# A change to a kernel

A Trainium2 kernel in raw Bass. Each change is traced through the code before it is run; then its result is given, and at the end why.

## The inputs

From the reference program:

~~~python
D_MODEL = 1024
BATCH = 1
SEQ = 512
DEPTH = 1
DEC_BATCH = 8
DEC_SEQ = 4
PAST_LEN = 4096
PAGE_SIZE = 128
MIX_WIDTH = D_MODEL
HGRN_WIDTH = MIX_WIDTH // 2
HGRN_HEADS = 4
HGRN_HEAD_DIM = HGRN_WIDTH // HGRN_HEADS
HGRN_KEY_DIM = 128
HGRN_KEY_WIDTH = HGRN_HEADS * HGRN_KEY_DIM
CONV_DIM = MIX_WIDTH - HGRN_WIDTH
CONV_GROUPS = 8
CONV_K = 3
IN_SIZES = [HGRN_KEY_WIDTH, HGRN_KEY_WIDTH, HGRN_WIDTH, HGRN_WIDTH,
            CONV_DIM, CONV_DIM, CONV_DIM]
N_IN = sum(IN_SIZES)
N_EXPERTS = 16
N_EXPERT_GROUPS = 4
EXPERTS_PER_GROUP = N_EXPERTS // N_EXPERT_GROUPS
TOP_K = 2
EXPERT_FF = 512
CHUNK = 64
ALPHA = (2 * DEPTH) ** 0.25
BETA = (8 * DEPTH) ** -0.25
LN_EPS = 1e-5
RMS_EPS = 1e-6
kernel_name = "hgrn2_shortconv_parallel_moe_decoder_step"
_drawn_inputs = setup_inputs
def setup_inputs(seed: int = 0) -> dict:
    key = jax.random.key(seed)
    ks = jax.random.split(key, 20)
    nrm = jax.random.normal
    f32 = jnp.float32
    return {
        "x_prompt": nrm(ks[0], (BATCH, SEQ, D_MODEL), f32),
        "x_sample": nrm(ks[1], (DEC_BATCH, DEC_SEQ, D_MODEL), f32),
        "state_hgrn": 0.5 * nrm(ks[2], (DEPTH, DEC_BATCH, HGRN_HEADS, HGRN_KEY_DIM, HGRN_HEAD_DIM), f32),
        "state_conv": nrm(ks[3], (DEPTH, DEC_BATCH, CONV_K - 1, CONV_DIM), f32),
        "w_in": nrm(ks[4], (DEPTH, D_MODEL, N_IN), f32) * D_MODEL ** -0.5,
        "w_out": nrm(ks[5], (DEPTH, MIX_WIDTH, D_MODEL), f32) * (MIX_WIDTH ** -0.5 * BETA),
        "lower_bounds": nrm(ks[6], (DEPTH, HGRN_KEY_WIDTH), f32),
        "hgrn_norm_g": 1.0 + 0.02 * nrm(ks[7], (DEPTH, HGRN_WIDTH), f32),
        "conv_w": nrm(ks[8], (DEPTH, CONV_K, CONV_DIM), f32) * CONV_K ** -0.5,
        "conv_norm_g": 1.0 + 0.02 * nrm(ks[9], (DEPTH, CONV_DIM), f32),
        "ln1_g": 1.0 + 0.02 * nrm(ks[10], (DEPTH, D_MODEL), f32),
        "ln1_b": 0.02 * nrm(ks[11], (DEPTH, D_MODEL), f32),
        "ln2_g": 1.0 + 0.02 * nrm(ks[12], (DEPTH, D_MODEL), f32),
        "ln2_b": 0.02 * nrm(ks[13], (DEPTH, D_MODEL), f32),
        "w_router": nrm(ks[14], (D_MODEL, N_EXPERTS), f32) * D_MODEL ** -0.5,
        "router_bias": 0.01 * nrm(ks[15], (N_EXPERTS,), f32),
        "w_gate": nrm(ks[16], (DEPTH, N_EXPERTS, D_MODEL, EXPERT_FF), f32) * D_MODEL ** -0.5,
        "w_up": nrm(ks[17], (DEPTH, N_EXPERTS, D_MODEL, EXPERT_FF), f32) * D_MODEL ** -0.5,
        "w_down": nrm(ks[18], (DEPTH, N_EXPERTS, EXPERT_FF, D_MODEL), f32) * (EXPERT_FF ** -0.5 * BETA),
    }
def setup_inputs(seed=0):
    import zlib
    import numpy as np
    out = dict(_drawn_inputs(seed))
    spreads = {}
    factors = {'ln2_g': 8.329, 'ln2_b': 7.927, 'router_bias': 3.388, 'hgrn_norm_g': 4.1}
    for name, (base, spread) in spreads.items():
        noise = np.random.default_rng([zlib.crc32(name.encode()), seed]).standard_normal(out[name].shape)
        drawn = base * np.exp(spread * noise) if base else spread * noise
        out[name] = __import__('jax').numpy.asarray(drawn.astype(out[name].dtype))
    for name, factor in factors.items():
        out[name] = (out[name] * factor).astype(out[name].dtype)
    return out
~~~

## The kernel

This version passes the check below. Parts that the changes do not touch are left out, as marked.

~~~python
from contextlib import ExitStack
import numpy as np
import concourse.bass as bass
from concourse import mybir
F32 = mybir.dt.float32
F32R = mybir.dt.float32r
U8 = mybir.dt.uint8
I32 = mybir.dt.int32
U32 = mybir.dt.uint32
ALU = mybir.AluOpType
ACT = mybir.ActivationFunctionType
AX = mybir.AxisListType.X
P = 128
D = 1024
KT = D // P
SEQ, DB, DS = 512, 8, 4
NS = DB * DS
T = SEQ + NS
HT = T // 2
NTT = (T + P - 1) // P
H = 4
NC = SEQ // P
LEVELS = 7
SLEVELS = 2
CW = 256
N_IN = 3584
NCH = N_IN // CW
NWO = D // CW
# ... lines 29 to 36 left out
ORDER = [("f", 2), ("f", 3), ("q", 0), ("q", 1), ("v", 4), ("v", 5), ("gc", 10), ("gc", 11),
         ("cx", 12), ("cx", 13), ("gb", 8), ("gb", 9), ("g", 6), ("g", 7)]
TOKEN_MAJOR = ("v", "g")
def out_tiles():
    out = []
    for o, (kind, _) in enumerate(ORDER):
        out += [(kind, o, j) for j in range(NTT if kind in TOKEN_MAJOR else CW // P)]
# ... lines 44 to 48 left out
C_ID, C_TRI, C_ONE, C_SEL, C_RST, C_SM = 0, 128, 256, 384, 416, 416 + T
C_QM = C_SM + 90
C_IO = C_QM + DB * NS
C_N = C_IO + P
SM_E16, SM_G4, SM_VAL, SM_SEQ, SM_TOK, SM_BLK = 0, 16, 20, 25, 33, 38
def constants():
    p = np.arange(P)
    c = np.zeros((P, C_N), np.float32)
    c[:, C_ID:C_ID + P] = np.eye(P)
    c[:, C_TRI:C_TRI + P] = p[:, None] < p[None, :]
# ... lines 59 to 61 left out
    t = np.arange(T)
    c[:, C_RST:C_RST + T] = np.where(t < SEQ, t % P != 0, (t - SEQ) % DS != 0)
# ... lines 64 to 69 left out
    s[:, SM_VAL:SM_VAL + NTT] = (np.arange(NTT)[None, :] * P + p[:, None]) < T
# ... lines 71 to 78 left out
def build(nc, a):
    ctx = ExitStack()
    def sem(name):
        return ctx.enter_context(nc.semaphore(name))
    with ctx:
        x1_dram = nc.dram_tensor("x1_by_token", (T, D), F32, kind="Internal").ap()
# ... lines 85 to 87 left out
        RA = ctx.enter_context(nc.sbuf_tensor("RA", [P, 68 * 256], F32R))
# ... lines 89 to 92 left out
        bank = [ctx.enter_context(nc.psum_tensor(f"bank{i}", [P, 512], F32)) for i in range(8)]
        def fa(off, n):
            return FA[:, off:off + n]
        const = fa(0, C_N)
        ident, tri = const[:, C_ID:C_ID + P], const[:, C_TRI:C_TRI + P]
        ones = const[:, C_ONE:C_ONE + P]
        groups = const[:, C_SEL:C_SEL + 32].rearrange("p (j g) -> p j g", j=4)
        reset = const[:, C_RST:C_RST + T]
        groups_t = const[0:8, C_RST:C_RST + 4 * P].rearrange("p (j c) -> p j c", j=4)
        small = const[:, C_SM:C_SM + 90]
        o_small = C_N
        params = fa(o_small, 88)
# ... lines 105 to 108 left out
        K = 256
        raw = [fa(8 * K + 2048 * i, 2048) for i in range(6)]
        raw += [fa(68 * K, 2048), fa(68 * K + 2 * H * T, 2048)]
        s0 = fa(32 * K, 4096).rearrange("p (b h v) -> p b h v", b=DB, h=H)
        A0 = 48 * K
        xn = fa(A0, NTT * D).rearrange("p (t n) -> p t n", t=NTT)
# ... lines 115 to 117 left out
        heads = lambda off: fa(off, H * T).rearrange("p (h t) -> p h t", h=H)
        q, k, b = heads(Q0), heads(Q0 + H * T), heads(Q0 + 2 * H * T)
        Z0 = Q0 + 3 * H * T
        z = heads(Z0)
        yc = heads(Z0)
        E0 = Z0 + H * T
        ex = [heads(E0), heads(E0 + H * T)]
        AT0 = E0 + 2 * H * T
# ... lines 126 to 129 left out
        sq = heads(U0)
# ... lines 131 to 134 left out
        k_tok = fa(E0 + H * T, H * NC * P).rearrange("p (h c k) -> p h c k", h=H, c=NC)
        state = fa(E0, NC * H * P).rearrange("p (c h v) -> p c h v", c=NC, h=H)
        k_tok_s = fa(Q0 + H * T, 512).rearrange("p (h k) -> p h k", h=H)
        v_msk = fa(Q0 + H * T + 512, DB * P).rearrange("p (b v) -> p b v", b=DB)
        h_gain = fa(Q0 + H * T + 1536, 512)
        B0 = Q0 + 2 * H * T
# ... lines 141 to 143 left out
        r_conv = fa(B0 + 1024, T)[0:8, :]
        xr = fa(E0, NTT * D).rearrange("p (t n) -> p t n", t=NTT)
        ln = fa(Q0, 4 * D).rearrange("p (i n) -> p i n", i=4)
        x1T = [fa(U0, 2 * D).rearrange("p (k t) -> p k t", k=KT),
               fa(B0, 2 * D).rearrange("p (k t) -> p k t", k=KT),
               fa(Z0 + 1024, KT * NS).rearrange("p (k t) -> p k t", k=KT)]
# ... lines 150 to 152 left out
        lg = fa(Z0 + 1024 + KT * NS, T)[0:E, :]
        xg = [fa(56 * K, D), fa(60 * K, D)]
        wr = fa(Z0, KT * E).rearrange("p (k e) -> p k e", k=KT)
        silu_g, hbuf = fa(64 * K, 512), fa(66 * K, 512)
        ysb = [fa(U0, D), fa(U0 + D, D)]
        y_a, y_b = fa(8 * K, NTT * D).rearrange("p (t n) -> p t n", t=NTT), \
            fa(28 * K, NTT * D).rearrange("p (t n) -> p t n", t=NTT)
        split = [[RA[:, (8 * (2 * s + w)) * K:(8 * (2 * s + w) + 8) * K] for w in range(2)] for s in range(3)]
        xT = [RA[:, 32 * K + w * KT * T:32 * K + (w + 1) * KT * T].rearrange("p (k t) -> p k t", k=KT)
              for w in range(2)]
# ... lines 163 to 168 stand in the diff
        s_hi, s_lo, s_tile = sem("hi_done"), sem("lo_done"), sem("tile_made")
        s_eva, s_evd = sem("evacuated_by_act"), sem("evacuated_by_dve")
        s_xt, s_xh, s_xl = sem("x_transposed"), sem("xT_hi"), sem("xT_lo")
        s_pt, s_pp = sem("param_transposed"), sem("param_ready")
        s_zero, s_fill = sem("zero_tile"), sem("slots_filled")
        s_abs, s_lnf, s_b = sem("abs_z"), sem("ln1p"), sem("b_ready")
        s_d, s_e, s_z, s_p, s_pc = sem("exponent"), sem("decay"), sem("decayed_qk"), sem("pairs"), sem("pairs_used")
        s_ps = sem("sample_pairs_used")
# ... lines 177 to 214 left out
        act_tiles = [n for n, (kind, _, _) in enumerate(TILES) if kind not in BY_DVE]
        dve_tiles = [n for n, (kind, _, _) in enumerate(TILES) if kind in BY_DVE]
# ... lines 217 to 221 left out
        def tile_banks(n):
            return (bank[n % 4], None) if TILES[n][0] in TOKEN_MAJOR else (bank[n % 2], bank[2 + n % 2])
# ... lines 224 to 226 left out
        def tiles_of(o):
            return [n for n, t in enumerate(TILES) if t[1] == o]
        def halves(view, L, n):
            w = view[:, :, 0:n].rearrange("p h (n s l) -> p h n s l", s=2, l=L)
            return w[:, :, :, 0, :], w[:, :, :, 1, :], w[:, :, :, 0, L - 1:L]
        def conv_pieces(h, pb, ps):
# ... lines 233 to 238 stand in the diff
            return slice(tt * P, min((tt + 1) * P, T))
        NP_LEVELS = (LEVELS + 1) * H
        OV_ORDER = (0, 1, 4, 5, 2, 3)
        mv1 = rt[:, 8:8 + 2 * NTT].rearrange("p (t s) -> p t s", s=2)
        eps_rms, eps_ln = rt[:, 20:21], rt[:, 21:22]
        shift = rt[:, 128:128 + NTT]
# ... lines 245 to 250 left out
        R0 = Z0 + KT * E
# ... lines 252 to 294 left out
            return 6 * bi + j - 1
        def split_slot(bi, j):
            if isinstance(bi, int) and bi == 0:
                return {0: 0, 1: 1, 4: 2, 5: 1}[j]
            if isinstance(bi, int) and bi == E:
                return j - 2
# ... lines 301 to 324 stand in the diff
                if c == NCH:
                    sp.wait_ge(s_fill, 16)
                    sp.dma_start(s0, a["state_hgrn"][0].rearrange("b h k v -> k b h v")).then_inc(s_s0, 16)
            sp.wait_ge(s_cbo, 1)
            sp.dma_start(a["out_conv_prompt"][0, 0, :, :], cb_out[0:2, :]).then_inc(s_cbs, 16)
            sp.dma_start(a["out_conv_sample"][0].rearrange("b j n -> (b j) n"), cb_out[2:18, :]).then_inc(s_cbs, 16)
# ... lines 331 to 337 left out
            sp.dma_start(xr[:, 0:4, :], a["x_prompt"][0].rearrange("(t p) n -> p t n", p=P)).then_inc(s_xr, 16)
            sp.dma_start(xr[0:NS, 4, :], a["x_sample"].rearrange("b t n -> (b t) n")).then_inc(s_xr, 16)
            for i, name in enumerate(("ln1_g", "ln1_b")):
# ... lines 341 to 355 left out
            def load(n, src):
                slot, _ = raw_place(n)
                sp.dma_start(raw[slot], src).then_inc(m_raw[slot], 16)
# ... lines 359 to 368 left out
            sp.wait_ge(s_lo, NCH + NWO - 2)
            load(0, source(0, 0, None))
            sp.wait_ge(s_lo, NCH + NWO - 1)
            load(1, source(1, 0, None))
            sp.wait_ge(s_lo, NCH + NWO)
# ... lines 374 to 395 left out
            with sp.If(0 < n_over):
                with sp.Fori(0, NOV // RING) as i:
                    for r in range(RING):
                        v = RING * i + r
                        with sp.If(v < n_over):
                            e = sp.value_load(itab[0:1, bass.ds(v + 1, 1)], min_val=0, max_val=E - 1)
                            for o, j in enumerate(OV_ORDER):
# ... lines 403 to 418 left out
        def _(pool):
            nc.gpsimd.memset(fa(32 * K, D), 0.0).then_inc(s_zero, 1)
            pool.wait_ge(s_zero, 1)
            pool.wait_ge(s_xl, 2 * NTT)
            fill_src = fa(32 * K, D).unsqueeze(1).broadcast_to([P, NOV, D])
            pool.wait_ge(s_lo, 2)
            pool.dma_start(yg_dram[E * P:NBLK * P, :].rearrange("(b p) n -> p b n", p=P), fill_src).then_inc(s_fill, 16)
            def exponents(l):
                L, n = 1 << l, T if l < SLEVELS else SEQ
# ... lines 428 to 432 left out
                nc.gpsimd.tensor_tensor(dr, br, mb, ALU.subtract)
                nc.gpsimd.tensor_tensor(dl, mb, bl, ALU.subtract).then_inc(s_d, 1)
# ... lines 435 to 438 left out
            for (c0, c1, w) in ((0, SEQ, P), (SEQ, T, DS)):
                bv = b[:, :, c0:c1].rearrange("p h (c t) -> p h c t", t=w)
                dv = ex[0][:, :, c0:c1].rearrange("p h (c t) -> p h c t", t=w)
                last = nc.gpsimd.tensor_tensor(dv, bv[:, :, :, w - 1:w].broadcast_to(list(bv.shape)), bv, ALU.subtract)
# ... lines 443 to 445 left out
            seq_cols = const[:, C_QM:C_QM + DB * NS].rearrange("p (b t) -> p b t", b=DB)
            for h in range(H):
                last = nc.gpsimd.tensor_tensor(q_msk[:, h], q[:, h, SEQ:T].unsqueeze(1).broadcast_to([P, DB, NS]), seq_cols, ALU.mult)
            last.then_inc(s_qm, 1)
            pool.wait_ge(s_hg, 16)
            for o in (NCH - 2, NCH - 1):
                half = slice((o % 2) * CW, (o % 2) * CW + CW)
                pool.wait_ge(s_eva, act_tiles.index(tiles_of(o)[-1]) + 1)
                nc.gpsimd.tensor_tensor(sg[:, 0:4, half], sg[:, 0:4, half],
                                        h_gain[:, half].unsqueeze(1).broadcast_to([P, 4, CW]), ALU.mult)
# ... lines 456 to 473 left out
            for n, j in enumerate((0, 1, 4)):
                pool.wait_ge(m_hi, n + 1)
                sl = split[split_slot(0, j)]
                nc.gpsimd.tensor_tensor(sl[1], raw[n], sl[0].bitcast(F32), ALU.subtract).then_inc(m_lo, 1)
# ... lines 478 to 517 left out
            for tt in range(NTT):
                rows = NS if tt == NTT - 1 else P
                for n, dst in enumerate((y_a, y_b)):
# ... lines 521 to 526 left out
            for par in range(2):
                pool.wait_ge(m_st[par], 16 * (E // 2))
        @block.scalar
        def _(act):
            chain = [0]
            def link(ins):
# ... lines 533 to 553 stand in the diff
                    if kind in BY_DVE:
                        continue
                    act.wait_ge(s_tile, n + 1)
                    pb, ps = tile_banks(n)
                    if kind in TOKEN_MAJOR:
                        rows = P if j < 4 else NS
                        dst, func = (v_tok, ACT.Copy) if kind == "v" else (sg, ACT.Silu)
                        nc.scalar.activation(dst[0:rows, j, (o % 2) * CW:(o % 2) * CW + CW], pb[0:rows, 0:CW],
# ... lines 562 to 564 left out
                    cols = [(pb[:, 0:HT], slice(0, HT)), (ps[:, 0:HT], slice(HT, T))]
                    if kind == "f":
                        for src, c in cols:
                            nc.scalar.activation(z[:, h, c], src, ACT.Copy)
                        for src, c in cols:
                            last = nc.scalar.activation(k[:, h, c], src, ACT.Sigmoid, scale=-1.0)
                        last.then_inc(s_eva, 1)
                    elif kind == "gc":
                        for dst, src in conv_pieces(h, pb, ps):
                            last = nc.scalar.activation(dst, src, ACT.Copy)
                        last.then_inc(s_eva, 1)
                    else:
                        for src, c in cols:
                            last = nc.scalar.activation(q[:, h, c], src, ACT.Silu)
                        last.then_inc(s_eva, 1)
            for o in range(NCH + 1):
# ... lines 581 to 588 left out
                if 0 <= l < LEVELS:
                    act.wait_ge(s_d, l + 1)
                    n = T if l < SLEVELS else SEQ
                    nc.scalar.activation(ex[l % 2][:, :, 0:n], ex[l % 2][:, :, 0:n], ACT.Exp).then_inc(s_e, 1)
                if o == 9:
                    act.wait_ge(s_selt, 1)
                    act.wait_ge(s_b, H)
                    nc.scalar.activation(const[0:8, C_RST:C_RST + 4 * P], bank[7][0:8, :], ACT.Copy).then_inc(s_sel, 1)
                if o == NCH - 1:
# ... lines 598 to 602 left out
                    nc.scalar.activation(sq[:, :, :], yc[:, :, :], ACT.Square).then_inc(s_csq, 1)
                    act.wait_ge(s_cbt, 1)
                    nc.scalar.activation(cb_out[0:18, :], bank[7][0:18, :], ACT.Copy).then_inc(s_cbo, 1)
                if o == NCH:
                    for g in range(2):
                        act.wait_ge(s_cms, g + 1)
                        nc.scalar.activation(r_conv[:, g * HT:(g + 1) * HT], bank[6 + g][0:8, 0:HT], ACT.Sqrt,
                                             bias=eps_rms[0:8, :], scale=1.0 / 64).then_inc(s_crt, 1)
            evacuate(NCH - 1)
            for j in range(4):
                act.wait_ge(s_cf, 2 * j + 2)
                nc.scalar.activation(xT[0][:, 4 + j, :], yc[:, j, :], ACT.Copy).then_inc(s_ch, 1)
            hi(NCH + 1)
# ... lines 616 to 622 left out
            def o_hi(i):
# ... lines 624 to 626 left out
                nc.scalar.activation(xT[0][:, 0:4, tok(tt)], o_bank(tt)[:, 0:4 * rows].rearrange("p (h t) -> p h t", h=H),
                                     ACT.Copy).then_inc(s_oh_, 1)
# ... lines 629 to 639 left out
            hi(NCH + 2)
            hi(NCH + 3)
# ... lines 642 to 647 left out
            def copy_x1T(tt):
                n = P if tt < 4 else NS
                for hf in range(2):
                    m = 2 * tt + hf
                    act.wait_ge(s_1t, m + 1)
                    nc.scalar.activation(x1T[tt // 2][:, 4 * hf:4 * hf + 4, (tt % 2) * P:(tt % 2) * P + n],
                                         bank[1 + m % 4][:, 0:4 * n].rearrange("p (k t) -> p k t", k=4), ACT.Copy).then_inc(s_1c, 1)
# ... lines 655 to 660 left out
            for g in range(3):
                act.wait_ge(s_lgt, g + 1)
                n = 2 * P if g < 2 else NS
                last = nc.scalar.activation(lg[:, 2 * g * P:2 * g * P + n], bank[5 + g][0:E, 0:n], ACT.Copy)
# ... lines 665 to 667 left out
            for n, j in enumerate((0, 1, 4)):
                act.wait_ge(m_raw[n], 16)
                nc.scalar.activation(split[split_slot(0, j)][0], raw[n], ACT.Copy).then_inc(m_hi, 1)
            def mhi(bi, j, s=None, i=0):
# ... lines 672 to 676 left out
                nc.scalar.activation(split[split_slot(bi, j)][0], raw[place], ACT.Copy).then_inc(m_hi, 1)
            def x_hi(bi, par):
                for c in range(2):
                    act.wait_ge(m_t, bi + 1)
                    nc.scalar.activation(xgT[par][0][:, 4 * c:4 * c + 4, :], bank[c][:, :].rearrange("p (k t) -> p k t", k=4),
                                         ACT.Copy).then_inc(m_th, 1)
            def h_hi(bi):
                act.wait_ge(m_ht, bi + 1)
                nc.scalar.activation(hT[0][:, :, :], bank[4][:, :].rearrange("p (k t) -> p k t", k=4),
                                     ACT.Copy).then_inc(m_hh, 1)
# ... lines 687 to 691 left out
            def y_half(bi, par):
# ... lines 693 to 695 left out
                nc.scalar.activation(ysb[par][:, 0:512], bank[5][:, :], ACT.Copy).then_inc(m_ya, 1)
            def step(bi, par, s=None, i=0):
                first, last = isinstance(bi, int) and bi == 0, isinstance(bi, int) and bi == E - 1
                after = None if s is None else s + 1
                if not first:
# ... lines 701 to 703 left out
                if first:
# ... lines 705 to 709 left out
                if not last and not first:
# ... lines 711 to 713 left out
                if not first:
# ... lines 715 to 731 left out
            with act.If(0 < n_over):
                with act.Fori(0, NOV // RING) as i:
                    for r in range(RING):
                        v, par = RING * i + r, r % 2
                        with act.If(v < n_over):
                            x_hi(E + v, par)
                            for s in range(6):
# ... lines 739 to 743 left out
                                nc.scalar.activation(split[s % 3][0], raw[place], ACT.Copy).then_inc(m_hi, 1)
# ... lines 745 to 750 left out
                            nc.scalar.activation(ysb[par][:, 0:512], bank[5][:, :], ACT.Copy).then_inc(m_ya, 1)
# ... lines 752 to 758 left out
        def _(dve):
            tt_, ts_, stt = nc.vector.tensor_tensor, nc.vector.tensor_scalar, nc.vector.scalar_tensor_tensor
            chain = [0]
            def link(ins):
                chain[0] += 1
                ins.then_inc(s_dv, 1)
                dve.wait_ge(s_dv, chain[0])
# ... lines 766 to 782 stand in the diff
                    kind, _, j = TILES[n]
                    if kind not in BY_DVE:
                        continue
                    dve.wait_ge(s_tile, n + 1)
                    pb, ps = tile_banks(n)
                    h = 2 * (o % 2) + j
                    if kind == "cx":
                        if o == 8 and j == 0:
                            dve.wait_ge(s_eva, act_tiles.index(tiles_of(7)[1]) + 1)
                            dve.wait_ge(s_pp, 1)
                        us = u[:, h, 2 + SEQ:UW].rearrange("p (b t) -> p b t", b=DB)
                        link(nc.vector.memset(u[:, h, 0:2], 0.0))
                        for dst, src in conv_pieces(h, pb, ps):
                            last = tt_(dst, dst, src, ALU.mult)
                        last.then_inc(s_evd, 1)
                        link(nc.vector.tensor_copy(us[:, :, 0:2],
                                                   params[:, 20:84].rearrange("p (b j t) -> p b j t", b=DB, j=2)[:, :, :, h]))
                        dve.wait_ge(s_evd, dve_tiles.index(n) + 1)
                        yp, ys = yc[:, h, 0:SEQ], yc[:, h, SEQ:T].rearrange("p (b t) -> p b t", b=DB)
# ... lines 802 to 809 left out
                    else:
                        tt_(yc[:, h, 0:HT], yc[:, h, 0:HT], pb[:, 0:HT], ALU.mult)
                        tt_(yc[:, h, HT:T], yc[:, h, HT:T], ps[:, 0:HT], ALU.mult).then_inc(s_evd, 1)
            def decayed(l):
                L, n = 1 << l, T if l < SLEVELS else SEQ
# ... lines 815 to 820 left out
            def take_pairs(li):
                for h in range(H):
                    p = li * H + h
                    dve.wait_ge(s_p, p + 1)
                    src = bank[4 + p % 3][:, :].rearrange("p (c t) -> p c t", c=NC)
                    if li == 0:
                        tt_(att[:, h, :, :], src, ident.unsqueeze(1).broadcast_to([P, NC, P]), ALU.mult).then_inc(s_pc, 1)
                    else:
                        m = masks[:, (li - 1) * P:li * P].unsqueeze(1).broadcast_to([P, NC, P])
                        nc.vector.copy_predicated(att[:, h, :, :], m, src).then_inc(s_pc, 1)
                if li <= SLEVELS:
                    src = bank[7][0:NS, 0:H * NS].rearrange("p (h t) -> p h t", h=H)
                    if li == 0:
                        tt_(att_s[0:NS], src, ident[0:NS, 0:NS].unsqueeze(1).broadcast_to([NS, H, NS]), ALU.mult).then_inc(s_ps, 1)
                    else:
                        m = masks[0:NS, (li - 1) * P:(li - 1) * P + NS].unsqueeze(1).broadcast_to([NS, H, NS])
                        nc.vector.copy_predicated(att_s[0:NS], m, src).then_inc(s_ps, 1)
                    dve.wait_ge(s_ps, li + 1)
                dve.wait_ge(s_pc, H * (li + 1))
            for o_ in range(NCH + 1):
                if o_ >= 2:
                    evacuate(o_ - 2)
                l = o_ - FIRST_LEVEL_STEP
# ... lines 844 to 850 stand in the diff
                    dve.wait_ge(s_eva, 4)
                    stt(ex[0][:, :, :], z[:, :, :], -1.0, z[:, :, :], ALU.mult, ALU.max).then_inc(s_abs, 1)
                if o_ == 4:
                    dve.wait_ge(s_lnf, 1)
                    link(stt(z[:, :, :], z[:, :, :], 0.0, ex[0][:, :, :], ALU.min, ALU.subtract))
                    for h in range(H):
# ... lines 857 to 862 left out
                if o_ == NCH - 1:
# ... lines 864 to 866 left out
                    link(nc.vector.tensor_copy(s0_decay.rearrange("p (b h) -> p h b", h=H), ex[1][:, :, SEQ + DS - 1:T:DS]))
# ... lines 868 to 876 left out
            for m in range(8):
                j, cols = m // 2, slice((m % 2) * HT, (m % 2 + 1) * HT)
                dve.wait_ge(s_cbc, m + 1)
                stt(yc[:, j, cols], yc[:, j, cols], params[:, 16 + j:17 + j], bank[6 + m % 2][:, 0:HT], ALU.mult,
                    ALU.mult).then_inc(s_cf, 1)
            for c in range(NC):
                dve.wait_ge(s_su, c + 1)
                pb = bank[4 + c % 2]
                if c == 0:
                    nc.vector.tensor_copy(state[:, 0, :, :], pb[:, :].rearrange("p (h v) -> p h v", h=H)).then_inc(s_st, 1)
                else:
                    dve.wait_ge(s_st, c)
                    for h in range(H):
                        last = stt(state[:, c, h, :], state[:, c - 1, h, :], p_decay[:, h, c:c + 1], pb[:, h * P:(h + 1) * P],
# ... lines 891 to 893 left out
                tt_(xT[1][:, 4 + c, :], yc[:, c, :], f(xT[0][:, 4 + c, :]), ALU.subtract).then_inc(s_cl, 1)
            def o_lo(i):
# ... lines 896 to 898 left out
                tt_(xT[1][:, 0:4, tok(tt)], o_bank(tt)[:, 0:4 * rows].rearrange("p (h t) -> p h t", h=H),
                    f(xT[0][:, 0:4, tok(tt)]), ALU.subtract).then_inc(s_ol, 1)
            dve.wait_ge(s_sg, 2)
            for i, tt in enumerate(range(NTT)):
# ... lines 903 to 919 left out
            lo(NCH + 1)
# ... lines 921 to 931 left out
            for c in range(NWO):
                for tt in range(NTT):
# ... lines 934 to 936 left out
                    dst = xr[0:rows, tt, c * CW:(c + 1) * CW]
                    stt(dst, dst, ALPHA, w_bank(n)[0:rows, 0:CW], ALU.mult, ALU.add).then_inc(s_wc, 1)
# ... lines 939 to 943 left out
                    if c == NWO - 1:
# ... lines 945 to 952 left out
                if c < 2:
                    lo(NCH + 2 + c)
                if c == 0:
                    dve.wait_ge(s_s0d, 1)
                if c < NWO - 1:
# ... lines 958 to 981 left out
            tt_(t3(r_l), t3(r_l), bc(mx, E), ALU.subtract).then_inc(s_rl, 1)
# ... lines 983 to 1005 left out
            link(ts_(t4(pm), gmask, 1.0, None, ALU.subtract))
# ... lines 1007 to 1030 left out
            link(tt_(on_, ob, nb, ALU.subtract))
            link(ts_(on_, on_, float(P), float(E * P - P), ALU.mult, ALU.add))
            link(tt_(on_, on_, small[:, SM_BLK:SM_BLK + E], ALU.subtract))
# ... lines 1034 to 1037 left out
            for n, oh in enumerate((r_o1, r_o2)):
# ... lines 1039 to 1043 left out
            tt_(in_blk, from_blk[:, :, 0:NBLK], from_blk[:, :, 1:NBLK + 1], ALU.subtract).then_inc(s_dv, 1)
# ... lines 1045 to 1048 left out
            for n in range(2):
                tt_(in_blk[:, n * NTT:(n + 1) * NTT], in_blk[:, n * NTT:(n + 1) * NTT], tok_ids, ALU.mult)
                sl = slice(n * NTT, (n + 1) * NTT)
                tt_(row_hot[:, sl], const[:, C_IO:C_IO + P].unsqueeze(1).broadcast_to([P, NTT, P]),
# ... lines 1053 to 1063 left out
            def mlo(bi, j, s=None, i=0):
                place, _ = raw_place(count_of(bi if s is None else s, j) - 1, i)
                dve.wait_ge(m_hi, count_of(bi, j))
                sl = split[split_slot(bi, j)]
                tt_(sl[1], raw[place], f(sl[0]), ALU.subtract).then_inc(m_lo, 1)
            def x_lo(bi, par):
                for c in range(2):
                    dve.wait_ge(m_th, 2 * bi + c + 1)
                    tt_(xgT[par][1][:, 4 * c:4 * c + 4, :], bank[c][:, :].rearrange("p (k t) -> p k t", k=4),
                        f(xgT[par][0][:, 4 * c:4 * c + 4, :]), ALU.subtract).then_inc(m_tl, 1)
            def h_lo(bi):
                dve.wait_ge(m_hh, bi + 1)
                tt_(hT[1][:, :, :], bank[4][:, :].rearrange("p (k t) -> p k t", k=4), f(hT[0][:, :, :]),
                    ALU.subtract).then_inc(m_hl, 1)
# ... lines 1078 to 1088 left out
            def step(bi, par, s=None, i=0):
                first, last = isinstance(bi, int) and bi == 0, isinstance(bi, int) and bi == E - 1
                after = None if s is None else s + 1
                if not first:
# ... lines 1093 to 1095 left out
                if first:
# ... lines 1097 to 1100 left out
                if not last and not first:
# ... lines 1102 to 1104 left out
                if not first:
# ... lines 1106 to 1124 left out
            with dve.If(0 < n_over):
                with dve.Fori(0, NOV // RING) as i:
                    for r in range(RING):
                        v, par = RING * i + r, r % 2
                        with dve.If(v < n_over):
                            x_lo(E + v, par)
                            for s in range(6):
# ... lines 1132 to 1134 left out
                                tt_(split[s % 3][1], raw[raw_place(6 * E + 6 * r + s)[0]], f(split[s % 3][0]), ALU.subtract).then_inc(m_lo, 1)
# ... lines 1136 to 1153 left out
            for tt in range(NTT):
                rows = P if tt < 4 else NS
                dve.wait_ge(s_ga[tt], 32)
                for n, y in enumerate((y_a, y_b)):
# ... lines 1158 to 1162 left out
                dve.wait_ge(s_dv, chain[0])
                nc.vector.bn_aggr(mv1[:, tt, :], stats[:, tt, :]).then_inc(s_fvar, 1)
                if tt:
                    final_gain(tt - 1)
                shift_scale(tt, s_fstd, s_fnm)
            final_gain(NTT - 1)
# ... lines 1169 to 1190 stand in the diff
                for n in tiles_of(o):
                    kind, _, j = TILES[n]
                    if n >= 2:
                        wait_evacuated(pe, bank_before(n))
                    pb, ps = tile_banks(n)
                    if kind in TOKEN_MAJOR:
                        rows = P if j < 4 else NS
                        for kt in range(KT):
                            for i, (x_, w_) in enumerate(((0, wh), (0, wl), (1, wh))):
                                last = mm(pb[0:rows, 0:CW], xT[x_][:, kt, tok(j)], w_[:, kt, :],
                                          start=(kt == 0 and i == 0), stop=(kt == KT - 1 and i == 2))
                    else:
                        for kt in range(KT):
                            for i, (w_, x_) in enumerate(((wh, 0), (wh, 1), (wl, 0))):
                                first, end = kt == 0 and i == 0, kt == KT - 1 and i == 2
                                lhs = w_[:, kt, j * P:(j + 1) * P]
                                mm(pb[:, 0:HT], lhs, xT[x_][:, kt, 0:HT], start=first, stop=end)
                                last = mm(ps[:, 0:HT], lhs, xT[x_][:, kt, HT:T], start=first, stop=end)
                    last.then_inc(s_tile, 1)
                    if o == NCH - 1 and j:
                        spread(2 * j - 2)
                        spread(2 * j - 1)
            def spread(m):
                if m == 0:
                    pe.wait_ge(s_crc, 1)
                if m >= 2:
                    pe.wait_ge(s_cf, m - 1)
                mm(bank[6 + m % 2][:, 0:HT], groups_t[:, m // 2, :], r_conv[:, (m % 2) * HT:(m % 2 + 1) * HT],
                   start=True, stop=True).then_inc(s_cbc, 1)
# ... lines 1220 to 1225 stand in the diff
                if li <= SLEVELS:
                    if li:
                        pe.wait_ge(s_ps, li)
                    for h in range(H):
                        last = mm(bank[7][0:NS, h * NS:(h + 1) * NS], lf[:, h, SEQ:T], rf[:, h, SEQ:T], start=True, stop=True)
                for h in range(H):
                    p = li * H + h
                    if p >= 3:
                        pe.wait_ge(s_pc, p - 2)
                    for c in range(NC):
                        cols = slice(c * P, (c + 1) * P)
# ... lines 1237 to 1243 stand in the diff
                if o_ == 7:
                    pe.wait_ge(s_ps, SLEVELS + 1)
                    for j in range(4):
                        last = tr(bank[7][0:8, j * P:(j + 1) * P], groups[:, j, :], ident)
                    last.then_inc(s_selt, 1)
                if o_ == 11:
                    pe.wait_ge(s_cb, 4)
                    pe.wait_ge(s_sel, 1)
                    for j in range(4):
                        last = tr(bank[7][0:18, j * P:(j + 1) * P], cb[:, j, :], ident)
                    last.then_inc(s_cbt, 1)
                if o_ == 12:
                    pe.wait_ge(s_kx, 1)
                    for m in range(H + 1):
                        if m >= 2:
                            pe.wait_ge(s_ktc, m - 1)
                        if m < H:
                            for c in range(NC):
                                last = tr(bank[4 + m % 2][:, c * P:(c + 1) * P], k[:, m, c * P:(c + 1) * P], ident)
                        else:
                            for h in range(H):
                                last = tr(bank[4][0:NS, h * P:(h + 1) * P], k[:, h, SEQ:T], ident)
# ... lines 1266 to 1269 left out
                    for g in range(2):
                        for j in range(4):
                            last = mm(bank[6 + g][0:8, 0:HT], groups[:, j, :], sq[:, j, g * HT:(g + 1) * HT],
# ... lines 1273 to 1277 left out
            def update(c):
                if c >= 2:
                    pe.wait_ge(s_st, c - 1)
                for h in range(H):
                    last = mm(bank[4 + c % 2][:, h * P:(h + 1) * P], k_tok[:, h, c, :], v_tok[:, c, h * P:(h + 1) * P],
                              start=True, stop=True)
                last.then_inc(s_su, 1)
            def prompt_o(c):
                cols = slice(c * P, (c + 1) * P)
                if c:
                    pe.wait_ge(s_st, c)
                for h in range(H):
                    vh = slice(h * P, (h + 1) * P)
                    last = mm(bank[c][:, vh], att[:, h, c, :], v_tok[:, c, vh], start=True, stop=(c == 0))
                    if c:
                        last = mm(bank[c][:, vh], q[:, h, cols], state[:, c - 1, h, :], start=False, stop=True)
# ... lines 1294 to 1305 left out
            def turn_o(i):
                rows = P if i < 4 else NS
                pe.wait_ge(s_on, i + 1)
                for h in range(H):
                    last = tr(o_bank(i)[:, h * rows:(h + 1) * rows], o_n[i % 2][0:rows, h * P:(h + 1) * P],
                              ident[0:rows, 0:rows])
                last.then_inc(s_ot, 1)
            for h in range(H):
                vh = slice(h * P, (h + 1) * P)
                mm(bank[6][0:NS, vh], att_s[0:NS, h, :], v_tok[0:NS, 4, vh], start=True, stop=False)
                for bi in range(DB):
                    last = mm(bank[6][0:NS, vh], q_msk[:, h, bi, :], s0[:, bi, h, :], start=False, stop=(bi == DB - 1))
# ... lines 1318 to 1322 left out
            for c in range(NWO):
                pe.wait_ge(s_lo, NCH + c + 1)
                wh, wl = chunk_weights((NCH + c) % 2, 0), chunk_weights((NCH + c) % 2, 1)
                for tt in range(NTT):
# ... lines 1327 to 1332 left out
                    for kt in range(KT):
                        for i, (x_, w_) in enumerate(((0, wh), (0, wl), (1, wh))):
                            last = mm(w_bank(n)[0:rows, 0:CW], xT[x_][:, kt, tok(tt)], w_[:, kt, :],
                                      start=(kt == 0 and i == 0), stop=(kt == KT - 1 and i == 2))
# ... lines 1337 to 1339 left out
                if c < NWO - 1:
                    for h, g in ((c, 0), (c, 1)) if c < 2 else ((2, 0), (2, 1), (3, 0), (3, 1)):
# ... lines 1342 to 1344 left out
                        mm(bank[1 + g][:, :], k_tok_s[0:NS, h, :], v_msk[0:NS, 4 * g:4 * g + 4, :],
                           start=True, stop=True).then_inc(s_sus, 1)
            def logits(g):
                t0, t1 = 2 * g * P, min((2 * g + 2) * P, T)
                pe.wait_ge(s_1c, min(4 * g + 4, 2 * NTT))
                pb = bank[5 + g][0:E, 0:t1 - t0]
                for kt in range(KT):
                    last = mm(pb, wr[:, kt, :], x1T[g][:, kt, :], start=(kt == 0), stop=(kt == KT - 1))
# ... lines 1353 to 1355 left out
            for tt in range(NTT):
# ... lines 1357 to 1361 left out
                for hf in range(2):
                    m = 2 * tt + hf
                    if m == 2:
                        pe.wait_ge(s_wc, NWO * NTT)
                    if m >= 4:
                        pe.wait_ge(s_1c, m - 3)
                    for j in range(4):
                        kt = 4 * hf + j
                        last = tr(bank[1 + m % 4][:, j * rows:(j + 1) * rows], xr[0:rows, tt, kt * P:(kt + 1) * P],
                                  ident[0:rows, 0:rows])
# ... lines 1372 to 1376 left out
            for tt in range(NTT):
                rows = P if tt < 4 else NS
                last = tr(bank[3][0:rows, tt * E:(tt + 1) * E], lg[:, tok(tt)], ident[0:E, 0:E])
            last.then_inc(s_lg, 1)
            pe.wait_ge(s_oh, 1)
            mm(bank[4][:, 0:NE], tri, choice, start=True, stop=True)
            mm(bank[4][:, NE:2 * NE], ones, choice, start=True, stop=True).then_inc(s_rk, 1)
            for n in range(2):
                pe.wait_ge(s_hot, n + 1)
                for tt in range(NTT):
                    rows, i = P if tt < 4 else NS, n * NTT + tt
                    last = mm(bank[5][:, 0:NBLK], row_hot[0:rows, i, :], in_blk[0:rows, i, :], start=(i == 0),
                              stop=(i == 2 * NTT - 1))
            last.then_inc(s_tab, 1)
            def x_turn(bi, par):
# ... lines 1392 to 1394 left out
                for c in range(2):
                    for t in range(4):
                        last = tr(bank[c][:, t * P:(t + 1) * P], xg[par][:, c * 512 + t:(c + 1) * 512:4], ident)
                last.then_inc(m_t, 1)
            def gate_up(out, par, slot, c, wait):
                pe.wait_ge(m_lo, wait)
                w = [split[slot][i].rearrange("p (t n) -> p t n", t=4) for i in range(2)]
                for t in range(4):
                    kt = 4 * c + t
                    for i, (x_, w_) in enumerate(((0, 0), (0, 1), (1, 0))):
                        last = mm(out[:, :], xgT[par][x_][:, kt, :], w[w_][:, t, :],
                                  start=(kt == 0 and i == 0), stop=(kt == KT - 1 and i == 2))
                last.then_inc(m_use, 1)
            def down(slot, c, wait):
                pe.wait_ge(m_lo, wait)
                w = [split[slot][i].rearrange("p (t n) -> p t n", t=2) for i in range(2)]
                for t in range(2):
                    kt = 2 * c + t
                    for i, (x_, w_) in enumerate(((0, 0), (0, 1), (1, 0))):
                        for g in range(2):
                            last = mm(bank[5 + g][:, :], hT[x_][:, kt, :], w[w_][:, t, 512 * g:512 * g + 512],
                                      start=(kt == 0 and i == 0), stop=(kt == 3 and i == 2))
                last.then_inc(m_use, 1)
            def h_turn(bi):
# ... lines 1419 to 1421 left out
                for kt in range(4):
                    c, t = kt // 2, kt % 2
                    last = tr(bank[4][:, kt * P:(kt + 1) * P], hbuf[:, c * 256 + t:(c + 1) * 256:2], ident)
# ... lines 1425 to 1430 left out
            def step(bi, par):
                first, last = isinstance(bi, int) and bi == 0, isinstance(bi, int) and bi == E - 1
                pe.wait_ge(m_tl, 2 * bi + 2)
                if not first:
                    pe.wait_ge(m_sg, bi)
                gate_up(bank[2], par, 0, 0, count_of(bi, 0))
                if not first:
                    h_turn(bi - 1)
                gate_up(bank[2], par, 1, 1, count_of(bi, 1))
                if not first:
# ... lines 1441 to 1478 left out
_INS = ["x_prompt", "x_sample", "state_hgrn", "state_conv", "w_in", "w_out", "hgrn_norm_g", "conv_w", "conv_norm_g",
# ... lines 1480 to 1482 left out
def kernel(**inputs):
# ... lines 1484 to 1486 left out
    const_f32, const_mask = constants()
    arrays = {name: np.ascontiguousarray(inputs[name]) for name in _INS}
    arrays["const_f32"], arrays["const_mask"] = const_f32, const_mask
# ... lines 1490 to 1496 left out
~~~

## The check

Each version is built for the chip and then run in the instruction-level simulator with its race detector on. The run must end, and the outputs must be finite and agree with the reference within bounds. A version can fail by a data race, a semaphore race, a deadlock, NaN or inf, wrong values, a read of memory that it has not written, or a refusal by the build. The simulator fills memory that was never written with NaN and refuses most reads of bytes that still belong to an earlier tile. The race detector takes semaphore waits and drains, with what follows from them, as order. Queue order serves between TensorE's matmuls and transposes, except in the row-tile case below; on another engine it does not order a compute instruction's write after an earlier compute instruction's read, whatever the distance. It also counts as data races, when nothing orders them, two engines on one PSUM bank and 32-partition quadrant, reads included; two matmuls from different row tiles of one tiling mode into one bank and quadrant; and two Pool instructions in which different Q7 cores both read or both write the same 16 partitions, the cores being counted from each operand's start partition. A wait on an engine's compute instruction covers its earlier compute instructions. Most reads of SBUF or PSUM bytes last written under another tensor's name are refused, padding included.

## Change 1, to the kernel above

~~~diff
--- before.py
+++ after.py
@@ -163,6 +163,7 @@
         xgT = [[RA[:, (48 + 8 * par + 4 * w) * K:(52 + 8 * par + 4 * w) * K].rearrange("p (k t) -> p k t", k=KT)
                 for w in range(2)] for par in range(2)]
         hT = [RA[:, (64 + 2 * w) * K:(66 + 2 * w) * K].rearrange("p (k t) -> p k t", k=4) for w in range(2)]
+        s_id, s_w0, s_h0, s_l0 = sem("ident_in"), sem("w0_first_half_in"), sem("hi_first_half"), sem("lo_first_half")
         s_const, s_mask, s_par, s_s0 = sem("const_in"), sem("mask_in"), sem("param_in"), sem("s0_in")
         s_x = [sem(f"x_in{i}") for i in range(NTT)]
         s_raw = [sem(f"raw_in{i}") for i in range(3)]
@@ -233,6 +234,8 @@
             us = u[:, h, 2 + SEQ:UW].rearrange("p (b t) -> p b t", b=DB)
             return [(u[:, h, 2:2 + HT], pb[:, 0:HT]), (u[:, h, 2 + HT:2 + SEQ], ps[:, 0:SEQ - HT]),
                     (us[:, :, 2:2 + DS], ps[:, SEQ - HT:HT].rearrange("p (b t) -> p b t", b=DB))]
+        def x_bank(m):
+            return m if m < 8 else m - 4
         def chunk_weights(s, w):
             return split[s][w].rearrange("p (k n) -> p k n", k=KT)
         def tok(tt):
@@ -301,24 +304,30 @@
             return j % 3
         @block.sync
         def _(sp):
-            sp.dma_start(const, a["const_f32"]).then_inc(s_const, 16)
+            sp.dma_start(const[:, C_ID:C_ID + P], a["const_f32"][:, C_ID:C_ID + P]).then_inc(s_id, 16)
             w_in = a["w_in"][0].rearrange("(k p) n -> p k n", p=P)
             w_out = a["w_out"][0].rearrange("(k p) n -> p k n", p=P)
             def load_w(c):
                 src = w_in[:, :, ORDER[c][1] * CW:(ORDER[c][1] + 1) * CW] if c < NCH \
                     else w_out[:, :, (c - NCH) * CW:(c - NCH + 1) * CW]
                 sp.dma_start(raw[c % 3].rearrange("p (k n) -> p k n", k=KT), src).then_inc(s_raw[c % 3], 16)
-            for tt in range(4):
-                sp.dma_start(xn[:, tt, :], a["x_prompt"][0, tt * P:(tt + 1) * P, :]).then_inc(s_x[tt], 16)
-            sp.dma_start(xn[0:NS, 4, :], a["x_sample"].rearrange("b t n -> (b t) n")).then_inc(s_x[4], 16)
-            load_w(0)
+            w0 = w_in[:, :, ORDER[0][1] * CW:(ORDER[0][1] + 1) * CW]
+            for hf in range(2):
+                cols, ks = slice(512 * hf, 512 * hf + 512), slice(4 * hf, 4 * hf + 4)
+                for tt in range(4):
+                    sp.dma_start(xn[:, tt, cols], a["x_prompt"][0, tt * P:(tt + 1) * P, cols]).then_inc(s_x[tt], 16)
+                sp.dma_start(xn[0:NS, 4, cols], a["x_sample"].rearrange("b t n -> (b t) n")[:, cols]).then_inc(s_x[4], 16)
+                sp.dma_start(raw[0].rearrange("p (k n) -> p k n", k=KT)[:, ks, :], w0[:, ks, :]).then_inc(
+                    s_w0 if hf == 0 else s_raw[0], 16)
+            load_w(1)
             pr = sq[:, 0, 0:P]
+            sp.dma_start(const[:, C_TRI:C_N], a["const_f32"][:, C_TRI:C_N]).then_inc(s_const, 16)
             sp.dma_start(fa(E0, LEVELS * P), a["const_mask"]).then_inc(s_mask, 16)
             sp.dma_start(pr[0:4, :], a["hgrn_norm_g"].rearrange("a (t p) -> (a t) p", p=P)).then_inc(s_par, 16)
             sp.dma_start(pr[4:16, :], a["conv_w"].rearrange("a j (t p) -> (a j t) p", p=P)).then_inc(s_par, 16)
             sp.dma_start(pr[16:20, :], a["conv_norm_g"].rearrange("a (t p) -> (a t) p", p=P)).then_inc(s_par, 16)
             sp.dma_start(pr[20:84, :], a["state_conv"].rearrange("a b j (t p) -> (a b j t) p", p=P)).then_inc(s_par, 16)
-            for c in range(1, NCH + NWO):
+            for c in range(2, NCH + NWO):
                 if c >= 3:
                     sp.wait_ge(s_lo, c - 2)
                 load_w(c)
@@ -533,21 +542,28 @@
                 chain[0] += 1
                 ins.then_inc(s_ac, 1)
                 act.wait_ge(s_ac, chain[0])
-            for m in range(2 * NTT):
-                tt, hf = m // 2, m % 2
-                n = P if tt < 4 else NS
-                act.wait_ge(s_xt, m + 1)
-                src = bank[m % 7][:, 0:4 * n].rearrange("p (k t) -> p k t", k=4)
-                nc.scalar.activation(xT[0][:, 4 * hf:4 * hf + 4, tok(tt)], src, ACT.Copy).then_inc(s_xh, 1)
-            act.wait_ge(s_pt, 1)
-            nc.scalar.activation(params[:, 0:84], bank[7][:, 0:84], ACT.Copy).then_inc(s_pp, 1)
+            def x_hi_front(hf):
+                for tt in range(NTT):
+                    m = NTT * hf + tt
+                    n = P if tt < 4 else NS
+                    act.wait_ge(s_xt, m + 1)
+                    src = bank[x_bank(m)][:, 0:4 * n].rearrange("p (k t) -> p k t", k=4)
+                    nc.scalar.activation(xT[0][:, 4 * hf:4 * hf + 4, tok(tt)], src, ACT.Copy).then_inc(s_xh, 1)
+            x_hi_front(0)
+            act.wait_ge(s_w0, 16)
+            nc.scalar.activation(split[0][0][:, 0:1024], raw[0][:, 0:1024], ACT.Copy).then_inc(s_h0, 1)
+            x_hi_front(1)
             def hi(o):
                 act.wait_ge(s_raw[o % 3], 16 * (o // 3 + 1))
                 if 2 <= o < NCH + 2:
                     act.wait_ge(s_tile, tiles_of(o - 2)[-1] + 1)
                 elif o >= NCH + 2:
                     act.wait_ge(s_w, NTT * (o - 1 - NCH))
-                nc.scalar.activation(split[o % 2][0], raw[o % 3], ACT.Copy).then_inc(s_hi, 1)
+                cs = slice(1024 if o == 0 else 0, 2048)
+                nc.scalar.activation(split[o % 2][0][:, cs], raw[o % 3][:, cs], ACT.Copy).then_inc(s_hi, 1)
+                if o == 1:
+                    act.wait_ge(s_pt, 1)
+                    nc.scalar.activation(params[:, 0:84], bank[7][:, 0:84], ACT.Copy).then_inc(s_pp, 1)
             def evacuate(o):
                 for n in tiles_of(o):
                     kind, _, j = TILES[n]
@@ -766,17 +782,22 @@
             f = lambda r: r.bitcast(F32)
             nc.vector.memset(eps_rms, RMS_EPS)
             link(nc.vector.memset(eps_ln, LN_EPS))
-            for m in range(2 * NTT):
-                tt, hf = m // 2, m % 2
-                n = P if tt < 4 else NS
-                dve.wait_ge(s_xh, m + 1)
-                src = bank[m % 7][:, 0:4 * n].rearrange("p (k t) -> p k t", k=4)
-                tt_(xT[1][:, 4 * hf:4 * hf + 4, tok(tt)], src, f(xT[0][:, 4 * hf:4 * hf + 4, tok(tt)]),
-                    ALU.subtract).then_inc(s_xl, 1)
-            dve.wait_ge(s_const, 16)
+            def x_lo_front(hf):
+                for tt in range(NTT):
+                    m = NTT * hf + tt
+                    n = P if tt < 4 else NS
+                    dve.wait_ge(s_xh, m + 1)
+                    src = bank[x_bank(m)][:, 0:4 * n].rearrange("p (k t) -> p k t", k=4)
+                    tt_(xT[1][:, 4 * hf:4 * hf + 4, tok(tt)], src, f(xT[0][:, 4 * hf:4 * hf + 4, tok(tt)]),
+                        ALU.subtract).then_inc(s_xl, 1)
+            x_lo_front(0)
+            dve.wait_ge(s_h0, 1)
+            tt_(split[0][1][:, 0:1024], raw[0][:, 0:1024], f(split[0][0][:, 0:1024]), ALU.subtract).then_inc(s_l0, 1)
+            x_lo_front(1)
             def lo(o):
                 dve.wait_ge(s_hi, o + 1)
-                tt_(split[o % 2][1], raw[o % 3], f(split[o % 2][0]), ALU.subtract).then_inc(s_lo, 1)
+                cs = slice(1024 if o == 0 else 0, 2048)
+                tt_(split[o % 2][1][:, cs], raw[o % 3][:, cs], f(split[o % 2][0][:, cs]), ALU.subtract).then_inc(s_lo, 1)
             par_g = lambda base, j: params[:, base + j:base + j + 1]
             def evacuate(o):
                 for n in tiles_of(o):
@@ -844,7 +865,8 @@
                 if 0 <= l - 1 <= LEVELS:
                     take_pairs(l - 1)
                 lo(o_)
-                if o_ == 0:
+                if o_ == 1:
+                    dve.wait_ge(s_const, 16)
                     dve.wait_ge(s_mask, 16)
                     link(nc.vector.tensor_copy(masks[:, :], fa(E0, LEVELS * P)))
                 if o_ == 3:
@@ -1169,22 +1191,41 @@
         @block.tensor
         def _(pe):
             mm, tr = nc.tensor.matmul, nc.tensor.transpose
-            pe.wait_ge(s_const, 16)
-            for m in range(2 * NTT):
-                tt, hf = m // 2, m % 2
-                rows = P if tt < 4 else NS
-                pe.wait_ge(s_x[tt], 16)
-                if m >= 7:
-                    pe.wait_ge(s_xl, m - 6)
-                for j in range(4):
-                    kt = 4 * hf + j
-                    last = tr(bank[m % 7][:, j * rows:(j + 1) * rows], xn[0:rows, tt, kt * P:(kt + 1) * P],
-                              ident[0:rows, 0:rows])
-                last.then_inc(s_xt, 1)
-            pe.wait_ge(s_par, 64)
-            tr(bank[7][:, 0:84], sq[0:84, 0, 0:P], ident[0:84, 0:84]).then_inc(s_pt, 1)
-            pe.wait_ge(s_xl, 2 * NTT)
-            pe.wait_ge(s_pp, 1)
+            def turn_x(hf):
+                for tt in range(NTT):
+                    m = NTT * hf + tt
+                    rows = P if tt < 4 else NS
+                    pe.wait_ge(s_x[tt], 16 * hf + 16)
+                    if m >= 8:
+                        pe.wait_ge(s_xl, m - 3)
+                    for j in range(4):
+                        kt = 4 * hf + j
+                        last = tr(bank[x_bank(m)][:, j * rows:(j + 1) * rows], xn[0:rows, tt, kt * P:(kt + 1) * P],
+                                  ident[0:rows, 0:rows])
+                    last.then_inc(s_xt, 1)
+            pe.wait_ge(s_id, 16)
+            turn_x(0)
+            def project_first():
+                wh, wl = chunk_weights(0, 0), chunk_weights(0, 1)
+                pe.wait_ge(s_xl, NTT)
+                pe.wait_ge(s_l0, 1)
+                for hf in range(2):
+                    if hf:
+                        turn_x(1)
+                        pe.wait_ge(s_xl, 2 * NTT)
+                        pe.wait_ge(s_lo, 1)
+                    for n in range(2):
+                        pb, ps = tile_banks(n)
+                        for kt in range(4 * hf, 4 * hf + 4):
+                            for i, (w_, x_) in enumerate(((wh, 0), (wh, 1), (wl, 0))):
+                                first, end = kt == 0 and i == 0, kt == KT - 1 and i == 2
+                                lhs = w_[:, kt, n * P:(n + 1) * P]
+                                mm(pb[:, 0:HT], lhs, xT[x_][:, kt, 0:HT], start=first, stop=end)
+                                last = mm(ps[:, 0:HT], lhs, xT[x_][:, kt, HT:T], start=first, stop=end)
+                        if hf:
+                            last.then_inc(s_tile, 1)
+                pe.wait_ge(s_par, 64)
+                tr(bank[7][:, 0:84], sq[0:84, 0, 0:P], ident[0:84, 0:84]).then_inc(s_pt, 1)
             def project(o):
                 pe.wait_ge(s_lo, o + 1)
                 wh, wl = chunk_weights(o % 2, 0), chunk_weights(o % 2, 1)
@@ -1220,6 +1261,7 @@
             def pairs(li):
                 if li == 0:
                     pe.wait_ge(s_eva, 8)
+                    pe.wait_ge(s_pp, 1)
                 else:
                     pe.wait_ge(s_z, li)
                 lf, rf = (k, q) if li == 0 else (ex[(li - 1) % 2], ex[(li - 1) % 2])
@@ -1237,7 +1279,10 @@
                         last = mm(bank[4 + p % 3][:, cols], lf[:, h, cols], rf[:, h, cols], start=True, stop=True)
                     last.then_inc(s_p, 1)
             for o_ in range(NCH):
-                project(o_)
+                if o_ == 0:
+                    project_first()
+                else:
+                    project(o_)
                 li = o_ - FIRST_LEVEL_STEP + 1
                 if 0 <= li <= LEVELS:
                     pairs(li)
~~~

### Trace

1. The diff, hunk by hunk.
 - New semaphores `s_id`, `s_w0`, `s_h0`, `s_l0`.
 - New `x_bank(m)`: m = 0..7 goes to banks 0..7, m = 8, 9 to banks 4, 5.
 - SP: `const` is loaded in two pieces (`s_id` for columns 0..127, `s_const` for the rest). x is loaded in two column halves, both on `s_x[tt]`. w0 is loaded in two halves on `s_w0` and `s_raw[0]`. `load_w(1)` moves ahead of const, and the loop starts at c = 2.
 - ACT: the x_hi work is split by half, with the first half of w0 split in between on `s_h0`. `hi(0)` does columns 1024..2047. The params copy moves into `hi(1)`.
 - DVE: the same split with `s_l0`. The `s_const` wait moves to `o_ == 1`, along with the masks copy.
 - PE: `turn_x`, `project_first`, and the params transpose after it. The `s_pp` wait moves to `pairs(0)`.

2. Const pieces. The first DMA fills columns C_ID..127 and the second C_TRI = 128..C_N-1, so every column is written. PE needs only `ident` at first, behind `pe.wait_ge(s_id, 16)`. DVE waits `s_const` at `o_ == 1`; its printed uses of `reset` or `ident` come in later steps (`o_ == 4`, `take_pairs`). PE reads `groups` at `o_ == 7` after `pe.wait_ge(s_ps, SLEVELS + 1)`, an increment that DVE makes after its `s_const` wait. DVE's reads of `ident` follow `s_p` from PE, which had waited `s_id`. The order is carried.

3. Banks of the transposes. hf = 0: m = 0..4 go into banks 0..4. `project_first` with hf = 0 writes banks 0, 2 (n = 0) and 1, 3 (n = 1). Could ACT or DVE still be reading those? `pe.wait_ge(s_xl, NTT)` needs 5 DVE subtractions, each behind its `s_xh`, so banks 0..4 are drained. hf = 1: m = 5, 6, 7 use fresh banks 5, 6, 7. m = 8 uses bank 4 after `s_xl >= 5` (m = 4 done), and m = 9 uses bank 5 after `s_xl >= 6` (m = 5 done). Both counts are exact. The 32-row transposes (m = 4 and m = 9) are separated by those waits from the 128-row ones in the same bank.

4. Accumulation. Four groups are open across `turn_x(1)`, in banks 0..3, one per bank; `start` is set only at kt = 0. By the Trainium skill's PSUM page a first matmul clears bits only in its own bank, and the transposes in between use banks 4..7, so no partial sum is lost. The second half does kt = 4..7 after `s_xl >= 10` and `s_lo >= 1`. `s_tile` reaches 2 at the end, as `hi(2)` expects.

5. Weight halves. kt 0..3 of `chunk_weights(0, w)` are columns 0..1023, made under `s_h0` then `s_l0`; PE waits `s_l0 >= 1`. The second half lands under `s_raw[0] = 16`, which is what `hi(0)` waits for. The two DMAs into `raw[0]` have separate semaphores, so neither can stand in for the other. Load 3 overwrites `raw[0]` after `s_lo >= 1`: DVE's earlier read under `s_l0` precedes it on that engine, and ACT's reads precede it through `s_h0` and `s_hi`.

6. Deadlock question: `hi(1)` makes ACT wait for `s_pt`. PE gives `s_pt` after the second half of `project_first`, which needs `s_lo >= 1`, which needs `hi(0)`, and that is earlier on ACT. It also needs `s_par = 64`, whose DMAs SP issues before its first wait (c = 3). Nothing loops back. Bank 7: m = 7 is drained by `s_xl >= 10` before the params transpose, and `pairs(0)` waits `s_pp` before rewriting it.

7. The x loads. SP issues, with no wait anywhere between them: for hf = 0 `xn[:, tt, 0:512]` `.then_inc(s_x[tt], 16)`, then w0's first half, then for hf = 1 `xn[:, tt, 512:1024]` `.then_inc(s_x[tt], 16)`. PE waits `pe.wait_ge(s_x[tt], 16 * hf + 16)`. In trip hf = 0, tt = 0 the wait is 16 while two DMAs, worth 32 in total, may both be in flight. Must the 16 come from the first DMA?

8. Does the shared SP queue settle that? The Trainium skill's DMA page says completion is not FIFO per issuing engine, that each of up to 16 SDMA engines posts its own +1, and that two DMAs in flight on one semaphore let a wait for the first pass on the second's increments. It asks for one semaphore per in-flight slot. Nothing on SP waits between the halves, and no PE or ACT step gates the second issue. So `s_x[0] >= 16` can be met by, say, 9 increments of the first half and 7 of the second, or by the second DMA alone. The removed code had one DMA on each `s_x[tt]`, so its wait for 16 was the full total.

9. The same holds for all five: for tt = 4, 32-row transfers also count 16 each. The second wait, 32, is the full total and is sound. The consequence of an early pass is that `tr(...)` with kt = 0..3 reads `xn[.., 0:512]` with no order after its DMA, so the bytes could still be unwritten.

10. Other shared semaphores on printed lines: `s_par` is waited at 64, the total of its four DMAs. `s_raw[1]` and `s_raw[2]` reload only after `s_lo`. Neither has an intermediate wait of this kind. The four added semaphores are few; the total count cannot be formed here.

11. Weighing. Banks, accumulation, weight halves, const pieces and progress all close. The ambiguous wait on `s_x[tt]` in `turn_x(0)` does not: it is the first x wait PE meets, and it is there on every schedule as a matter of order even if the simulated timing delivers the halves in order. The unordered transpose read of `xn` follows from it (a data race, second in rank). The forecast is that the detector reports the semaphore race on `s_x`.

Verdict before the run: it fails with a semaphore race (chance of passing: 8 in 100).

### Result

The version failed with a semaphore race.

~~~text
SemaphoreRace: PE (I-3139) waits for semaphore $108 x_in0 >= 16, which can be met by SP (I-53) (incremented it to 16) and also by SP (I-59) (incremented it to 32): on hardware the wait may pass after either.
~~~

## Trying a fix

Steps 7 to 9 found this. PE's `s_x[tt]` wait at 16 is the message's `x_in0 >= 16`; SP's I-53 and I-59 are the first-half and second-half loads of `xn[:, 0]`. A separate semaphore, waited at its 5 * 16 total, separates the halves for every tile.

~~~diff
--- before.py
+++ after.py
@@ -167,4 +167,5 @@
         s_const, s_mask, s_par, s_s0 = sem("const_in"), sem("mask_in"), sem("param_in"), sem("s0_in")
         s_x = [sem(f"x_in{i}") for i in range(NTT)]
+        s_x_half = sem("x_second_half_in")
         s_raw = [sem(f"raw_in{i}") for i in range(3)]
         s_hi, s_lo, s_tile = sem("hi_done"), sem("lo_done"), sem("tile_made")
@@ -316,6 +317,8 @@
                 cols, ks = slice(512 * hf, 512 * hf + 512), slice(4 * hf, 4 * hf + 4)
                 for tt in range(4):
-                    sp.dma_start(xn[:, tt, cols], a["x_prompt"][0, tt * P:(tt + 1) * P, cols]).then_inc(s_x[tt], 16)
-                sp.dma_start(xn[0:NS, 4, cols], a["x_sample"].rearrange("b t n -> (b t) n")[:, cols]).then_inc(s_x[4], 16)
+                    sp.dma_start(xn[:, tt, cols], a["x_prompt"][0, tt * P:(tt + 1) * P, cols]).then_inc(
+                        s_x_half if hf else s_x[tt], 16)
+                sp.dma_start(xn[0:NS, 4, cols], a["x_sample"].rearrange("b t n -> (b t) n")[:, cols]).then_inc(
+                    s_x_half if hf else s_x[4], 16)
                 sp.dma_start(raw[0].rearrange("p (k n) -> p k n", k=KT)[:, ks, :], w0[:, ks, :]).then_inc(
                     s_w0 if hf == 0 else s_raw[0], 16)
@@ -1196,5 +1199,5 @@
                     m = NTT * hf + tt
                     rows = P if tt < 4 else NS
-                    pe.wait_ge(s_x[tt], 16 * hf + 16)
+                    pe.wait_ge(s_x_half if hf else s_x[tt], 16 * NTT if hf else 16)
                     if m >= 8:
                         pe.wait_ge(s_xl, m - 3)
~~~

Each `s_x[tt]` now receives one DMA, so 16 is its total. The second halves share `s_x_half`, waited only at 80, their full total, so no subset can pass it. SP issues all ten loads before its first wait, so progress holds. One added semaphore is a small risk. A fault hidden behind the first, in the moved constant, parameter or weight waits, is the larger one, though the printed order closes. Chance of passing: 84 in 100.

The patched version passed the check.

The pass confirms that each x wait now needs its full total; the version was not run on a chip. The patch cures the fault, but orders more than needed: at `hf = 1` the first transpose waits for all five second-half loads through the 80, so tile-by-tile overlap there is given up. A second-half semaphore per tile in `s_x_half`'s place would keep it.

## Why change 1 failed

The rule is on the Trainium skill's DMA page: the engines of a DMA finish independently, so two DMAs in flight on one semaphore can fill each other's count. Before the change each `s_x[tt]` had a single DMA, so its wait for 16 was the full total.

A chip could be harmed: by that page the wait may pass before the first half has landed, and the transposes would then read stale `xn` (not run).

The trace in hindsight. The forecast before the change's run was right. Steps 7 and 8 decided it. Recounted, the bank and semaphore numbers in steps 3 to 6 agree with the printed lines: `m - 3` gives 5 and 6 for m = 8 and 9. Step 2 speaks of printed DVE uses of `reset`, but no printed DVE line uses it: a use at `o_ == 4` could stand only in left-out lines, so that part of the step was not shown. Step 10 leaves the semaphore total unformed; the patched version, with one semaphore more, still built. Its pass settles, for the simulator, the doubts on banks, open accumulation groups, the weight halves and the moved `s_pt` wait. The second fault in rank, the unordered read of `xn`, goes away there with the same lines.

To carry over. When one DMA is split into several that still add to one semaphore, check every wait below the full total: a later piece can meet it unless that piece is ordered after the wait, or after the increments that the wait counts. Where neither order exists, give the pieces that are waited for separately their own semaphores.
